# A change to a kernel

A Trainium2 kernel in raw Bass. Each change is traced through the code before it is run; then its result is given, and at the end why.

## The inputs

From the reference program:

~~~python
D_MODEL = 2048
BATCH = 1
SEQ = 256
DEPTH = 1
RET_HEADS = 8
RET_QK_DIM = 128
RET_V_DIM = 256
RET_QK_WIDTH = RET_HEADS * RET_QK_DIM
RET_V_WIDTH = RET_HEADS * RET_V_DIM
RET_CHUNK = 128
ROPE_BASE = 10000.0
S5_GROUP = 16
S5_WIDTH = D_MODEL // 2
S5_GROUPS = S5_WIDTH // S5_GROUP
S5_STATE = 64
DT_MIN = 1e-3
DT_MAX = 1e-1
D_FF = -(-8 * D_MODEL // (3 * 256)) * 256
NORM_EPS = 1e-6
GN_EPS = 1e-5
IN_SIZES = (RET_QK_WIDTH, RET_QK_WIDTH, RET_V_WIDTH, RET_V_WIDTH, S5_WIDTH, D_MODEL, D_MODEL)
IN_WIDTH = sum(IN_SIZES)
IN_SPLITS = tuple(int(s) for s in np.cumsum(IN_SIZES)[:-1])
BRANCH_WIDTH = D_MODEL // 2
N_BRANCH = 3
ATTN_HEAD_DIM = 128
ATTN_HEADS = BRANCH_WIDTH // ATTN_HEAD_DIM
ATTN_WIDTH = ATTN_HEADS * ATTN_HEAD_DIM
MOBA_BLOCK = 256
MOBA_TOPK = 3
QUERY_CHUNK = 64
GLA_HEADS = 4
GLA_VAL_DIM = BRANCH_WIDTH // GLA_HEADS
GLA_KEY_DIM = GLA_VAL_DIM // 2
GLA_KEY_WIDTH = GLA_HEADS * GLA_KEY_DIM
GLA_VAL_WIDTH = GLA_HEADS * GLA_VAL_DIM
CONV_K = 3
def setup_inputs(seed=0):
    out = dict(first_inputs(seed))
    for name, value in second_inputs(seed + 1).items():
        if name != "x":
            out[name + "_2"] = value
    return out
def setup_inputs(seed=0):
    import zlib
    import numpy as np
    out = dict(_drawn_inputs(seed))
    spreads = {}
    factors = {'ssm_a_re': 64.0,
     'norm1_w_2': 3.236,
     'gla_b_2': 8.0,
     'gla_norm_w_2': 40.344,
     'norm2_w_2': 16.528,
     'final_norm_w_2': 8.537}
    for name, (base, spread) in spreads.items():
        noise = np.random.default_rng([zlib.crc32(name.encode()), seed]).standard_normal(out[name].shape)
        drawn = base * np.exp(spread * noise) if base else spread * noise
        out[name] = __import__('jax').numpy.asarray(drawn.astype(out[name].dtype))
    for name, factor in factors.items():
        out[name] = (out[name] * factor).astype(out[name].dtype)
    return out
~~~

## The kernel

This version passes the check below. Parts that the changes do not touch are left out, as marked.

~~~python
from contextlib import ExitStack
import concourse.bass as bass
from concourse import mybir
F32 = mybir.dt.float32
F32R = mybir.dt.float32r
I32 = mybir.dt.int32
ALU = mybir.AluOpType
ACT = mybir.ActivationFunctionType
AX_X = mybir.AxisListType.X
P = 128
T = 256
D = 2048
KT = D // P
HALF = 1024 // P
FF = 5632 // P
HEADS = 8
GLA_HEADS = 4
V_DIM = 256
RANK = 16
GLA_CHUNKS = 4
S5_TILES = 32
LEVELS = 8
NORM_EPS = 1e-6
GN_EPS = 1e-5
QK_SCALE = 128.0 ** -0.5
GLA_TAU = 16.0
GELU_IN = (2.0 / 3.141592653589793) ** 0.5
GELU_CUBE = 0.044715
TURN_HI = 6.28125
TURN_LO = 0.0019353071795864769
TURN = TURN_HI + TURN_LO
PI_IN = 3.1415925
ROUND = 1.5 * 2.0 ** 23
SLOTS = 4
W, ADA = "w", "ada"
class Phase:
    def __init__(self, iters, blocks, outs, summed=False, beside=1):
        self.iters, self.blocks, self.outs, self.summed, self.beside = iters, blocks, outs, summed, beside
        self.opens = False
        self.tiles = [n for kind, n in blocks if kind == W]
        self.asides = len(blocks) - len(self.tiles)
        assert len(self.tiles) % SLOTS == 0 and outs % 2 == 0
        self.offsets = [sum(n for _, n in blocks[:j]) * P * P for j in range(len(blocks))]
        self.words = sum(n for _, n in blocks) * P * P
    def uses(self, g, m):
        return g * (len(self.tiles) // SLOTS) + (self.first_block // SLOTS + m // SLOTS + 1)
    def weight_count(self, g, m):
        return g * len(self.tiles) + (self.first_weight + m + 1)
    def out_count(self, g, o):
        return g * self.outs + (self.first_out + o + 1)
    def asides_in(self, k):
        return len(range(k, self.asides, self.beside))
    def aside_count(self, g, i):
        k = i % self.beside
        return g * self.asides_in(k) + (self.first_aside[k] + i // self.beside + 1)
    def tiles_of(self, m):
        return self.tiles[m] if m < len(self.tiles) else KT
# ... lines 58 to 91 left out
def one(n):
    return bass.ds(n, 1)
class Own:
    def __init__(self, eng, sem):
        self.eng, self.sem, self.base, self.per, self.g, self.k, self.shift = eng, sem, 0, 0, 0, 0, 0
    def enter(self, per, g, first=0):
        self.per, self.k = per, 0
        self.g, self.shift = (0, 0) if isinstance(g, int) else (g, first * per)
    def leave(self, times=1):
        assert self.k == self.per, f"{self.k} own steps, {self.per} were stated"
        self.base += self.per * times
        self.per = self.g = self.k = self.shift = 0
    def mark(self, ins):
        ins.then_inc(self.sem, 1)
        self.k += 1
        return self.g * self.per + (self.base + self.k - self.shift)
    def step(self, ins):
        self.eng.wait_ge(self.sem, self.mark(ins))
        if not self.per:
            self.leave_straight()
    def leave_straight(self):
        self.base, self.k = self.base + self.k, 0
def program(nc, dram, out):
    ph = schedule()
    with ExitStack() as ctx:
        def sb(stack, name, shape, dt=F32):
            return stack.enter_context(nc.sbuf_tensor(name, shape, dt))
        def sem(name):
            return ctx.enter_context(nc.semaphore(name))
# ... lines 121 to 127 left out
        half = [sb(ctx, f"half{i}", [P, T]) for i in range(2)]
        ident = sb(ctx, "ident", [P, P])
        ones = sb(ctx, "ones", [P, P])
        gains = sb(ctx, "gains_sb", [P, 7, KT])
        mod = sb(ctx, "mod", [P, 96])
        b_ada = sb(ctx, "b_ada_sb", [P, 96])
        gain = sb(ctx, "gain", [P, 4, KT])
        ada_sum = sb(ctx, "ada_sum", [P, 6])
# ... lines 136 to 144 left out
        with ExitStack() as block1:
            c_act = sb(block1, "c_act", [P, D])
            with ExitStack() as mixer:
                rope = sb(mixer, "rope_sb", [P, 2, T])
                lag = sb(mixer, "lag_sb", [P, T])
                log_g = sb(mixer, "log_g_sb", [P, HEADS])
# ... lines 151 to 162 left out
                u = sb(mixer, "u", [P, HALF, T])
                s5_a = sb(mixer, "s5_a_sb", [P, 3, S5_TILES])
                s5_d = sb(mixer, "s5_d_sb", [P, HALF])
                s5_p = sb(mixer, "s5_p", [P, S5_TILES, 4 * LEVELS + 3])
# ... lines 167 to 257 left out
                    mixed = sb(late, "mixed_split", [P, KT, 2 * T], F32R)
                    with ExitStack() as conv:
                        cb = sb(conv, "conv_b", [P, T])
                        cc = sb(conv, "conv_c", [P, T])
                        cu = sb(conv, "conv_u", [P, T])
                        cp = sb(conv, "conv_p", [P, T + 2])
                        cy = sb(conv, "conv_y", [P, T])
                    mg = [sb(late, f"mg{i}", [P, T]) for i in range(2)]
                    br = [sb(late, f"br{i}", [P, T]) for i in range(3)]
                    y_out = sb(late, "y_out", [P, T])
            with ExitStack() as ffn:
                f2 = sb(ffn, "ffn2_split", [P, FF, 2 * T], F32R)
                f2_a = [sb(ffn, f"ffn2_a{i}", [P, T]) for i in range(2)]
                f2_b = [sb(ffn, f"ffn2_b{i}", [P, T]) for i in range(2)]
                f2_t = [sb(ffn, f"ffn2_t{i}", [P, T]) for i in range(2)]
                y_down = sb(ffn, "y_down", [P, T])
        def bank(name):
            return ctx.enter_context(nc.psum_tensor(name, [P, 2 * T], F32))
        acc = [bank("acc0"), bank("acc1")]
        p_turn, p_score, p_o, p_norm, p_z, p_y = (bank(n) for n in ("p_turn", "p_score", "p_o", "p_norm", "p_z", "p_y"))
        raw_in = [sem(f"raw_in{s}") for s in range(SLOTS)]
        slot_free = [sem(f"slot_free{s}") for s in range(SLOTS)]
        hi_done, lo_done = sem("hi_done"), sem("lo_done")
        half_done, evac_done = sem("half_done"), sem("evac_done")
        c_in, x_in, start_in, late_in = sem("c_in"), sem("x_in"), sem("start_in"), sem("late_in")
        ones_set, part_done = sem("ones_set"), sem("part_done")
        c_tanh, c_done = sem("c_tanh"), sem("c_done")
        sq_done, sums_done, std_done = sem("sq_done"), sem("sums_done"), sem("std_done")
        sq_used = sem("sq_used")
        n_done, n_hi, h_done = sem("n_done"), sem("n_hi"), sem("h_done")
        dve_own, act_own, pool_own = sem("dve_own"), sem("act_own"), sem("pool_own")
        s5_trig, s5_params = sem("s5_trig"), sem("s5_params")
        s5_b_in = [sem(f"s5_b_in{i}") for i in range(2)]
        s5_c_in = [sem(f"s5_c_in{i}") for i in range(2)]
        z_done, x_half, x_ready = sem("z_done"), sem("x_half"), sem("x_ready")
        scan_core, scan_done, y_part = sem("scan_core"), sem("scan_done"), sem("y_part")
        s5_y_done, s5_sq, s5_in, s5_tanh, s5_m, s5_hi, s5_done = (
            sem(n) for n in ("s5_y_done", "s5_sq", "s5_in", "s5_tanh", "s5_m", "s5_hi", "s5_done"))
        R = {n: sem("ret_" + n) for n in ("rope", "decay", "turned", "scored", "v_n", "masked", "summed", "o", "mean",
                                          "dev", "sq", "var", "std", "tanh", "out", "hi", "done")}
        A = {n: sem("att_" + n) for n in ("turned", "scored", "v_n", "max", "exp", "p", "p_turned", "p_t", "summed",
                                          "hi", "done")}
        B = {n: sem("gla_" + n) for n in ("qk", "turned", "scored", "v_n", "intra", "kv", "s1", "states", "summed", "o",
                                          "var", "std", "tanh", "out", "hi", "done")}
        B0 = {n: sem("gate_" + n) for n in ("hi", "lo", "down", "half", "ad", "z", "zb", "abs", "ln", "log", "cum", "decays", "norm", "zero")}
        gr_tanh, gs_tanh, gb_tanh, mm_done, mm_hi, mm_split = (
            sem(n) for n in ("gr_tanh", "gs_tanh", "gb_tanh", "mm_done", "mm_hi", "mm_split"))
        m_done = sem("m_done")
        f_tanh, f_done, f_hi, f_split = sem("f_tanh"), sem("f_done"), sem("f_hi"), sem("f_split")
# ... lines 307 to 312 left out
        BY_POOL = {"glu": (0, 1), "out1": (1,), "ffa": (1,)}
        aside_mul, mod_done = [sem("aside_mul0"), sem("aside_mul1")], sem("mod_done")
        aside_after = {"glu": (s5_done, HALF), "ffa": (y_done, KT)}
        BY_PE = (0, 2, 4)
        block = ctx.enter_context(nc.Block())
        def opening(g):
            return isinstance(g, int) and g == 0
        def bodies(eng, p, first=0, last=0):
            for g in range(first):
                yield g
            if p.iters - last == first + 1:
                yield first
            elif p.iters - last > first:
                with eng.Fori(first, p.iters - last) as g:
                    yield g
            for g in range(p.iters - last, p.iters):
                yield g
# ... lines 330 to 333 left out
        def s5_due(name, g, m, lead=0):
            n = len(ph[name].tiles)
            due = []
            for i, at in enumerate(S5_Y):
                back = (at - lead) // n
                if (at - lead) % n == m and not (back and opening(g)):
                    due.append((i, 4 * (S5_FIRST[name] - back) + i))
            return due
        ret_flat = ret[:].rearrange("p h j c -> p (h j) c")
        gla_flat = o_gla[:].rearrange("p h j c -> p (h j) c")
        def pool_count(name, g, i):
            before = {"glu": (0, 0), "out1": (0, 8), "ffa": (0, 12)}[name]
            return ph[name].asides_in(i % 2) * g + (before[i % 2] + i // 2 + 1)
        @block.sync
        def _(sp):
            sp.dma_start(c_act[:], dram["c_rows"]).then_inc(c_in, 16)
            for name, p in ph.items():
                for g in bodies(sp, p, first=name == "ada"):
                    m = i = 0
                    for (kind, n), offset in zip(p.blocks, p.offsets):
                        src = dram["w_" + name][g, offset:offset + n * P * P].rearrange("(p c) -> p c", p=P)
                        if kind == W:
                            if not (p.summed and isinstance(g, int)):
# ... lines 357 to 374 left out
        def _(pe):
            mm = nc.tensor.matmul
            def product(p, g, o, pieces):
                count = p.out_count(g, o)
                dst = acc[o % 2]
                if not isinstance(count, int) or count > 2:
                    pe.wait_ge(evac_done, count - 2)
                for i, (m, t0, n, moving, k0) in enumerate(pieces):
# ... lines 383 to 385 left out
                    for t in range(n):
                        end = i == len(pieces) - 1 and t == n - 1
                        mm(dst[:], hi[s][:, t0 + t, :], moving[:, k0 + t, :], start=i == 0 and t == 0, stop=False,
                           skip_group_check=True)
                        ins = mm(dst[:, T:], lo[s][:, t0 + t, :], moving[:, k0 + t, 0:T], start=False, stop=end,
                                 skip_group_check=True)
                    if t0 + n == whole:
# ... lines 393 to 395 left out
            def opening_pair(p, ready):
                pe.wait_ge(lo_done, p.weight_count(0, 1))
                if p.first_out:
                    pe.wait_ge(evac_done, p.first_out)
                for t in range(KT):
                    pe.wait_ge(h_done, ready + t + 1)
                    for o in range(2):
                        mm(acc[o][:], hi[o][:, t, :], h[:, t, :], start=t == 0, stop=False, skip_group_check=True)
                        ins = mm(acc[o][:, T:], lo[o][:, t, :], h[:, t, 0:T], start=False, stop=t == KT - 1,
                                 skip_group_check=True)
                        if t == KT - 1:
                            ins.then_inc(slot_free[o], 1)
            def add_squares(stage):
                if stage:
                    pe.wait_ge(std_done, stage)
                for kt in range(KT):
                    pe.wait_ge(sq_done, KT * stage + kt + 1)
                    mm(p_norm[:, 0:T], ones[:], tile[kt % 2][:], start=kt == 0, stop=kt == KT - 1).then_inc(sq_used, 1)
            def add_features(stage):
                pe.wait_ge(sq_used, KT * (stage + 1))
                mm(p_norm[:, 0:T], ones[:], sq_sum[:], start=True, stop=True).then_inc(sums_done, 1)
            def s5_steps(name, g, m, tail=False):
                base = 4 * S5_FIRST[name]
                for i, tile in s5_due(name, g, m):
                    ut = g + tile // 4
                    pe.wait_ge(s5_c_in[i % 2], 32 * g + 16 * (tile // 2 + 1))
                    pe.wait_ge(scan_done, 4 * g + (tile + 1))
                    if i == 0 and not (isinstance(ut, int) and ut == 0):
                        pe.wait_ge(s5_y_done, ut)
                    for c in range(2):
                        ins = mm(p_y[:, 0:T], s5_c[i % 2][:, c, :], s5_x[i % 2][:, c, :], start=i == 0 and c == 0,
                                 stop=i == 3 and c == 1)
                    ins.then_inc(y_part, 1)
                if not tail and m in S5_Z:
                    i = S5_Z.index(m)
                    before = 4 * g + (base + i)
                    pe.wait_ge(s5_b_in[i % 2], 32 * g + 16 * (base // 2 + i // 2 + 1))
                    if not (isinstance(before, int) and before == 0):
                        pe.wait_ge(x_ready, before)
                    for c in range(2):
                        ins = mm(p_z[:, c * T:(c + 1) * T], s5_b[i % 2][:, c, :], u[:, g + S5_FIRST[name], :],
                                 start=True, stop=True)
                    ins.then_inc(z_done, 1)
            pe.wait_ge(ones_set, 2)
            pe.wait_ge(start_in, 16 * 8)
            add_squares(0)
            p = ph["u"]
            opening_pair(p, 0)
            for g in range(p.iters):
                for o in range(2 if g == 0 else 0, 4):
                    product(p, g, o, [(o, 0, 16, h, 0)])
            def ret_scores(g, i, n):
                pe.wait_ge(evac_done, ph["heads"].out_count(g, 6 * i - 3))
                for s in range(2):
                    for j in range(2):
                        ins = nc.tensor.transpose(p_turn[:, s * T + j * P:s * T + (j + 1) * P],
                                                  v_t[:, j, s * P:(s + 1) * P], ident[:])
                ins.then_inc(R["turned"], 1)
                pe.wait_ge(R["rope"], n)
                mm(p_score[:, 0:T], qk_rot[:, 1, 0:P], qk_rot[:, 0, :], start=True, stop=True)
                mm(p_score[:, T:T + P], qk_rot[:, 1, P:T], qk_rot[:, 0, P:T], start=True, stop=True).then_inc(R["scored"], 1)
            def ret_values(g, i, n):
                pe.wait_ge(R["v_n"], n)
                pe.wait_ge(R["masked"], n)
                for j in range(2):
                    mm(p_o[:, j * T:(j + 1) * T], v_n[:, 0, j * P:(j + 1) * P], scores[:, 0:T], start=True, stop=False)
                    ins = mm(p_o[:, j * T + P:(j + 1) * T], v_n[:, 1, j * P:(j + 1) * P], scores[:, T:T + P],
                             start=False, stop=True)
                ins.then_inc(R["summed"], 1)
            def ret_mean(g, i, n):
                pe.wait_ge(R["o"], n)
                mm(p_norm[:, 0:T], ones[:], o_t[:, 0, :], start=True, stop=False)
                mm(p_norm[:, 0:T], ones[:], o_t[:, 1, :], start=False, stop=True).then_inc(R["mean"], 1)
            def ret_var(g, i, n):
                pe.wait_ge(R["sq"], n)
                mm(p_norm[:, T:], ones[:], qk_sin[:, 0, :], start=True, stop=False)
                mm(p_norm[:, T:], ones[:], qk_sin[:, 1, :], start=False, stop=True).then_inc(R["var"], 1)
# ... lines 473 to 502 left out
            def full_width(p, pieces, stage):
                for g in bodies(pe, p):
                    for o in range(4):
                        product(p, g, o, pieces(o))
                add_features(stage)
            def narrow(moving):
                return lambda o: [(o, 0, 16, moving, 0)]
            def wide(moving):
                return lambda o: [(3 * o, 0, 16, moving, 0), (3 * o + 1, 0, 16, moving, 16), (3 * o + 2, 0, 12, moving, 32)]
# ... lines 512 to 514 left out
            def hidden(p, ready=None):
                if ready is not None:
                    opening_pair(p, ready)
                for g in bodies(pe, p, first=ready is not None):
                    for m in range(2 if ready is not None and opening(g) else 0, 8):
                        product(p, g, m, [(m, 0, 16, h, 0)])
# ... lines 521 to 525 left out
            def att_scores(g, i, n, par):
                pe.wait_ge(evac_done, ph["att"].out_count(g, 3 * i - 1))
                for s in range(2):
                    ins = nc.tensor.transpose(p_turn[:, s * P:(s + 1) * P], att_v[par][:, s * P:(s + 1) * P], ident[:])
                ins.then_inc(A["turned"], 1)
                for s in range(2):
                    ins = mm(p_score[:, s * T:(s + 1) * T], att_q[par][:, s * P:(s + 1) * P], att_k[par][:],
                             start=True, stop=True)
                ins.then_inc(A["scored"], 1)
            def att_turn(g, i, n, par):
                pe.wait_ge(A["p"], n)
                nc.tensor.transpose(p_z[:, 0:P], ex[:, 0, 0:P], ident[:])
                nc.tensor.transpose(p_z[:, P:T], ex[:, 1, 0:P], ident[:])
                nc.tensor.transpose(p_z[:, T:T + P], ex[:, 1, P:T], ident[:]).then_inc(A["p_turned"], 1)
            def att_values(g, i, n, par):
                pe.wait_ge(A["p_t"], n)
                pe.wait_ge(A["v_n"], n)
                mm(p_o[:, 0:T], av_n[:, 0, :], ex_t[:, 0:T], start=True, stop=False)
                mm(p_o[:, P:T], av_n[:, 1, :], ex_t[:, T:T + P], start=False, stop=True).then_inc(A["summed"], 1)
            def gate_down():
                pe.wait_ge(B0["lo"], 1)
                for k in range(KT):
                    mm(p_score[0:RANK, :], wa_hi[:, k, :], h[:, k, :], start=k == 0, stop=False, skip_group_check=True)
                    ins = mm(p_score[0:RANK, T:], wa_lo[:, k, :], h[:, k, 0:T], start=False, stop=k == KT - 1,
                             skip_group_check=True)
                ins.then_inc(B0["down"], 1)
            def gate_up():
                pe.wait_ge(B0["ad"], 1)
                for n in range(GLA_HEADS):
                    ins = mm((p_turn if n < 2 else p_o)[:, n % 2 * T:(n % 2 + 1) * T], gla_up[:, n * P:(n + 1) * P], gla_ad[:],
                             start=True, stop=True)
                ins.then_inc(B0["z"], 1)
# ... lines 558 to 572 left out
            def gla_scores(g, i, n, par):
                pe.wait_ge(evac_done, ph["gla"].out_count(g, 6 * i - 3))
                for s in range(2):
                    for j in range(2):
                        nc.tensor.transpose(p_turn[:, s * T + j * P:s * T + (j + 1) * P],
                                            gv_t[:, j, s * P:(s + 1) * P], ident[:])
                pe.wait_ge(B["qk"], n)
                for s in range(2):
                    ins = nc.tensor.transpose(p_z[:, s * P:(s + 1) * P], k_dec[:, s * P:(s + 1) * P], ident[:])
                ins.then_inc(B["turned"], 1)
                for s in range(2):
# ... lines 584 to 586 left out
            def gla_states(g, i, n, par):
                pe.wait_ge(B["v_n"], n)
                for c, dst in enumerate((p_y[:, 0:T], p_y[:, T:], p_z[:, T:])):
                    ins = mm(dst, k_dec_n[:, c, :], gv_n[:, c // 2, :], start=True, stop=True)
                ins.then_inc(B["kv"], 1)
            def gla_values(g, i, n, par):
                pe.wait_ge(B["intra"], n)
                pe.wait_ge(B["states"], n)
                for j in range(2):
                    for s in range(2):
                        mm(p_o[:, j * T + s * P:j * T + (s + 1) * P], gv_n[:, s, j * P:(j + 1) * P], intra[:, s, :],
                           start=True, stop=False)
                        for c in range(max(1, 2 * s), 2 * s + 2):
                            ins = mm(p_o[:, j * T + 64 * c:j * T + 64 * c + 64], state[c - 1][:, j * P:(j + 1) * P],
                                     q_in[par][:, 64 * c:64 * c + 64], start=False, stop=c == 2 * s + 1)
                ins.then_inc(B["summed"], 1)
            def gla_var(g, i, n, par):
                pe.wait_ge(B["o"], n)
                mm(p_norm[:, 0:T], ones[:], go_sq[:, 0, :], start=True, stop=False)
                mm(p_norm[:, 0:T], ones[:], go_sq[:, 1, :], start=False, stop=True).then_inc(B["var"], 1)
# ... lines 607 to 644 left out
        def _(act):
            run = nc.scalar.activation
            own = Own(act, act_own)
            COPY = ACT.Copy
            def split_hi(p, g, m):
                n, s = p.tiles_of(m), m % SLOTS
                act.wait_ge(raw_in[s], p.uses(g, m) * 16)
                run(hi[s][:, 0:n, :], raw[s][:, 0:n, :], COPY).then_inc(hi_done, 1)
            def half_out(p, g, o, m, part=None):
                s = m % SLOTS
                count = p.out_count(g, o)
                if part is None:
                    act.wait_ge(slot_free[s], p.uses(g, m))
                else:
                    act.wait_ge(part_done, part)
                if not isinstance(count, int) or count > 2:
                    act.wait_ge(evac_done, count - 2)
                run(half[o % 2][:], acc[o % 2][:, T:], COPY).then_inc(half_done, 1)
            def ahead(p, g, m, end=False):
                if not (end and m + 2 >= len(p.tiles) or p.opens and opening(g) and m < 2):
                    split_hi(p, g, m + 2)
            def evacuated(p, g, o):
                act.wait_ge(evac_done, p.out_count(g, o))
            def ada_aside(name, g, i, tile):
                k = i % 2
                buffer, count = aside[name][k], ph[name].aside_count(g, i)
                act.wait_ge(aside_mul[k], pool_count(name, g, i))
                run(buffer[:], buffer[:], COPY, accum_out=ada_sum[:, 5:6]).then_inc(aside_free[k], 1)
                act.wait_ge(aside_free[k], count)
                run(mod[:, one(tile)], ada_sum[:, 5:6], ACT.Identity, bias=b_ada[:, one(tile)], scale=0.5).then_inc(mod_done, 1)
            def square_of(stage, src, kt, par):
                n = kt + (16 * stage)
                if not isinstance(n, int) or n >= 2:
                    act.wait_ge(sq_used, n - 1)
                run(tile[par][:], src, ACT.Square).then_inc(sq_done, 1)
            def std_of(stage):
                if stage in BY_PE:
                    act.wait_ge(sq_used, KT * (stage + 1))
                else:
                    act.wait_ge(sums_done, len([n for n in range(stage + 1) if n not in BY_PE]))
                run(rstd[:], p_norm[:, 0:T], ACT.Sqrt, bias=eps[:, 0:1], scale=1.0 / D).then_inc(std_done, 1)
            def residual_squares(stage, updates):
                with act.Fori(0, KT // 8) as q:
                    for b in range(8):
                        act.wait_ge(y_done, 8 * q + (16 * updates + b + 1))
                        square_of(stage, x[:, 8 * q + b, :], 8 * q + b, b % 2)
            def split_h(stage, shift=None):
                with act.Fori(0, KT // 8) as q:
                    for b in range(8):
                        k = 8 * q + b
                        act.wait_ge(n_done, k + (16 * stage + 1))
                        if shift is None:
                            ins = run(h[:, k, 0:T], normed[:, k, T:], COPY)
                        else:
                            ins = run(h[:, k, 0:T], normed[:, k, T:], ACT.Identity, bias=mod[:, one(8 * q + (shift + b))])
                        ins.then_inc(n_hi, 1)
            def start():
                for dst, name in ((s5_a, "s5_a"), (gains, "gains"), (b_ada, "b_ada_c"), (ident, "identity"), (rope, "rope"),
                                  (lag, "lag"), (log_g, "log_g"), (s5_d, "s5_d")):
                    act.dma_start(dst[:], dram[name]).then_inc(start_in, 16)
                act.dma_start(s5_b[0][:], dram["s5_b"][0]).then_inc(s5_b_in[0], 16)
                act.wait_ge(c_in, 16)
                run(c_tanh_half[:], c_act[:], ACT.Tanh, scale=0.5).then_inc(c_tanh, 1)
                act.dma_start(x[:], dram["x_t"]).then_inc(x_in, 16)
                act.wait_ge(start_in, 16 * 8)
                run(s5_t[:, 0, :], s5_a[:, 2, :], ACT.Exp).then_inc(s5_trig, 1)
                act.wait_ge(s5_params, 1)
                run(s5_t[:, 1, :], s5_t[:, 1, :], ACT.Exp)
                own.step(run(s5_t[:, 4, :], s5_t[:, 3, :], ACT.Sin, scale=0.5))
                run(s5_t[:, 3, :], s5_t[:, 3, :], ACT.Sin).then_inc(s5_trig, 1)
                act.wait_ge(x_in, 16)
                for kt in range(KT):
                    square_of(0, x[:, kt, :], kt, kt % 2)
                act.wait_ge(ones_set, 2)
                std_of(0)
                split_hi(ph["u"], 0, 0)
                split_hi(ph["u"], 0, 1)
                split_hi(ph["u"], 0, 2)
                split_h(0, 0)
                split_hi(ph["u"], 0, 3)
            def s5_steps(name, g, m, early, tail=False, end=False):
                first = S5_FIRST[name]
                if early:
                    n = len(ph[name].tiles)
                    if not tail and (m + 1) % n in S5_Z and not (m + 1 == n and end):
                        i = S5_Z.index((m + 1) % n)
                        s = 4 * g + (4 * (first + (m + 1) // n) + i)
                        if not isinstance(s, int) or s >= 2:
                            act.wait_ge(z_done, s - 1)
                        act.dma_start(s5_b[i % 2][:], dram["s5_b"][s]).then_inc(s5_b_in[i % 2], 16)
                    for i, tile in s5_due(name, g, m, lead=1):
                        s = 4 * g + tile
                        if not isinstance(s, int) or s >= 2:
                            act.wait_ge(y_part, s - 1)
                        act.dma_start(s5_c[i % 2][:], dram["s5_c"][s]).then_inc(s5_c_in[i % 2], 16)
                    return
                if not tail and m in S5_Z:
# ... lines 742 to 841 left out
            def down(p, stage, y, blocks, updates=None):
                for g in bodies(act, p, last=updates == 3):
                    end = updates == 3 and isinstance(g, int)
                    for m in range(4 * blocks):
                        ahead(p, g, m, end)
                        if m % blocks == blocks - 1:
# ... lines 848 to 855 left out
                            square_of(stage, y[:, 4 * g + o, :], 4 * g + o, o % 2)
            def ffn(p, pair0, dst, first, a, t):
                for g in bodies(act, p, first=p.opens):
                    for i in range(4):
# ... lines 860 to 867 left out
                        act.wait_ge(f_done, 4 * g + (pair0 + i + 1))
                        run(dst[:, 4 * g + (first + i), 0:T], a[i % 2][:], COPY, scale=0.5).then_inc(f_hi, 1)
            down(ph["out1"], 1, y1, 1)
            split_hi(ph["ffa"], 0, 2)
# ... lines 872 to 878 left out
            down(ph["down1"], 3, y2, 3)
            for dst, name in ((wa_raw, "gla_down"), (ago, "ago"), (slopes, "slopes"), (causal, "chunk_causal"),
                              (carry, "chunk_carry"), (gla_up, "gla_up"), (gla_b, "gla_b"), (gla_norm, "gla_norm"),
                              (conv_w, "conv_w")):
                act.dma_start(dst[:], dram[name]).then_inc(late_in, 16)
            split_hi(ph["att"], 0, 2)
            std_of(3)
# ... lines 886 to 888 left out
            split_h(2)
            act.wait_ge(late_in, 16 * 9)
            run(wa_hi[:], wa_raw[:], COPY).then_inc(B0["hi"], 1)
            def gate_half():
                act.wait_ge(B0["down"], 1)
                run(gla_ad[:], p_score[0:RANK, T:], COPY).then_inc(B0["half"], 1)
# ... lines 895 to 1016 left out
        def _(dve):
# ... lines 1018 to 1020 left out
            MUL, ADD, SUB = ALU.mult, ALU.add, ALU.subtract
            def split_lo(p, g, m):
                n, s = p.tiles_of(m), m % SLOTS
                dve.wait_ge(hi_done, p.weight_count(g, m))
                tt(lo[s][:, 0:n, :], raw[s][:, 0:n, :], hi[s][:, 0:n, :], SUB).then_inc(lo_done, 1)
            def ahead(p, g, m, end=False):
                if not (end and m + 2 >= len(p.tiles) or p.opens and opening(g) and m < 2):
                    split_lo(p, g, m + 2)
            def evac(p, g, o, dst, own_use=False):
                count = p.out_count(g, o)
                dve.wait_ge(half_done, count)
                tt(dst, acc[o % 2][:, 0:T], half[o % 2][:], ADD).then_inc(evac_done, 1)
                if own_use:
                    dve.wait_ge(evac_done, count)
            def ada(weights, landed, done, count, i, tile):
                dve.wait_ge(landed, 16 * count)
                v.tensor_tensor_reduce(weights, weights, c_act[:], 1.0, 0.0, MUL, ADD, ada_sum[:, i:i + 1]).then_inc(done, 1)
                dve.wait_ge(done, count)
                own.step(stt(mod[:, one(tile)], ada_sum[:, i:i + 1], 0.5, b_ada[:, one(tile)], MUL, ADD))
            def ada_aside(name, g, i, tile):
                k = i % ph[name].beside
                ada(aside[name][k][:], aside_in[k], aside_free[k], ph[name].aside_count(g, i), i, tile)
            def one_plus(i, n, t0):
                own.step(stt(gain[:, i, :], mod[:, t0:t0 + KT], 1.0, gains[:, n, :], ADD, MUL))
            def gated(i, n, t0):
                own.step(tt(gain[:, i, :], mod[:, t0:t0 + KT], gains[:, n, :], MUL))
            def inverse_std(stds):
                dve.wait_ge(std_done, stds)
                own.step(v.reciprocal(rstd[:], rstd[:]))
            def norm(stage, stds, by, shift=None):
                inverse_std(stds)
                def scaled(k):
                    stt(normed[:, k, T:], x[:, k, :], by(k), rstd[:], MUL, MUL).then_inc(n_done, 1)
                def split(k, shift_at):
                    dve.wait_ge(n_hi, k + (16 * stage + 1))
                    if shift is None:
                        ins = tt(h[:, k, T:], normed[:, k, T:], h[:, k, 0:T], SUB)
                    else:
                        ins = stt(h[:, k, T:], normed[:, k, T:], mod[:, one(shift_at)], h[:, k, 0:T], ADD, SUB)
                    ins.then_inc(h_done, 1)
                LEAD, STEP = 2, 7
# ... lines 1062 to 1069 left out
            def residual(y, i, stds):
                inverse_std(stds)
                with dve.Fori(0, KT // 4) as q:
# ... lines 1073 to 1081 left out
                    own.leave(KT // 4)
            def s5_angles():
                def half_op(dst, src, s1, op0, s2=None, op1=None):
                    own.step(v.tensor_scalar(dst, src, s1, s2, op0) if op1 is None else
                             v.tensor_scalar(dst, src, s1, s2, op0, op1))
                dve.wait_ge(s5_trig, 1)
                t = [s5_t[:, n, :] for n in range(12)]
                tt(t[1], s5_a[:, 0, :], t[0], MUL)
                own.step(tt(t[2], s5_a[:, 1, :], t[0], MUL))
                half_op(t[5], t[2], 1.0 / TURN, MUL)
                half_op(t[5], t[5], ROUND, ADD)
                half_op(t[5], t[5], -ROUND, ADD)
                own.step(stt(t[3], t[5], -TURN_HI, t[2], MUL, ADD))
                own.step(stt(t[3], t[5], -TURN_LO, t[3], MUL, ADD))
                v.tensor_scalar(t[3], t[3], PI_IN, -PI_IN, ALU.min, ALU.max).then_inc(s5_params, 1)
            def s5_powers():
                t = [s5_t[:, n, :] for n in range(12)]
                a_re, a_im = s5_a[:, 0, :], s5_a[:, 1, :]
                dve.wait_ge(s5_trig, 2)
                own.step(tt(t[5], t[4], t[4], MUL))
                own.step(v.tensor_scalar(t[5], t[5], -2.0, 1.0, MUL, ADD))
                power = [[s5_p[:, :, 4 * k + c] for c in range(4)] for k in range(LEVELS)]
                re, im, _, _ = power[0]
                tt(re, t[1], t[5], MUL)
                tt(im, t[1], t[3], MUL)
                tt(t[6], a_re, a_re, MUL)
                own.step(tt(t[7], a_im, a_im, MUL))
                own.step(tt(t[6], t[6], t[7], ADD))
                own.step(v.reciprocal(t[6], t[6]))
                own.step(v.tensor_scalar(t[7], re, -1.0, None, ADD))
                tt(t[8], t[7], a_re, MUL)
                tt(t[9], im, a_im, MUL)
                tt(t[10], im, a_re, MUL)
                own.step(tt(t[11], t[7], a_im, MUL))
                tt(t[8], t[8], t[9], ADD)
                own.step(tt(t[10], t[10], t[11], SUB))
                tt(s5_p[:, :, 32], t[8], t[6], MUL)
                own.step(stt(s5_p[:, :, 33], t[8], -1.0, t[6], MUL, MUL))
                own.step(stt(s5_p[:, :, 34], t[10], -1.0, t[6], MUL, MUL))
                for k in range(LEVELS):
                    re, im, neg, again = power[k]
                    v.tensor_scalar(neg, im, -1.0, None, MUL)
                    ins = v.tensor_copy(again, re)
                    if k + 1 < LEVELS:
                        tt(t[5], re, re, MUL)
                        tt(t[6], im, im, MUL)
                        own.step(stt(power[k + 1][1], re, 2.0, im, MUL, MUL))
                        own.step(tt(power[k + 1][0], t[5], t[6], SUB))
                ins.then_inc(s5_params, 1)
            v.memset(ones[:], 1.0).then_inc(ones_set, 1)
            v.memset(eps[:, 0:1], NORM_EPS)
            v.memset(eps[:, 1:2], GN_EPS).then_inc(ones_set, 1)
            dve.wait_ge(c_tanh, 1)
            own.step(stt(c_act[:], c_tanh_half[:], 1.0, c_act[:], ADD, MUL))
            s5_angles()
            p = ph["ada"]
            for g in bodies(dve, p, first=1):
                own.enter(4, g, first=1)
                for j in range(4):
                    ada(raw[j][:].rearrange("p k c -> p (k c)"), raw_in[j], slot_free[j], p.uses(g, j), j, 4 * g + j)
                own.leave(1 if isinstance(g, int) else p.iters - 1)
                if isinstance(g, int):
                    s5_powers()
            one_plus(0, 0, KT)
            split_lo(ph["u"], 0, 0)
            split_lo(ph["u"], 0, 1)
            norm(0, 1, lambda k: gain[:, 0, one(k)], 0)
            split_lo(ph["u"], 0, 2)
            split_lo(ph["u"], 0, 3)
            p = ph["u"]
            for g in range(p.iters):
                for o in range(4):
                    ahead(p, g, o)
                    if o >= 2:
                        ada_aside("u", g, o - 2, 2 * g + (2 * KT + o - 2))
                    evac(p, g, o, u[:, 4 * g + o, :])
            def carry_on(xs, now, to, frm):
                re, neg_im = xs[:, 0, :], xs[:, 1, :]
                stt(re[:, to], re[:, frm], now[:, 0:1], re[:, to], MUL, ADD)
                own.step(stt(neg_im[:, to], neg_im[:, frm], now[:, 0:1], neg_im[:, to], MUL, ADD))
                stt(re[:, to], neg_im[:, frm], now[:, 1:2], re[:, to], MUL, ADD)
                return stt(neg_im[:, to], re[:, frm], now[:, 2:3], neg_im[:, to], MUL, ADD)
            def s5_last(name, g, m):
                for i, tile in s5_due(name, g, m, lead=1):
                    dve.wait_ge(scan_core, 4 * g + (tile + 1))
                    carry_on(s5_x[i % 2], s5_now[i % 2], slice(2, T, 2), slice(1, T - 1, 2)).then_inc(scan_done, 1)
            def s5_steps(name, g, m, tail=False):
                first = S5_FIRST[name]
                if not tail and m in S5_Z:
                    i = S5_Z.index(m)
                    s = 4 * g + (4 * first + i)
                    dve.wait_ge(x_half, s + 1)
                    xs, now = s5_x[i % 2], s5_now[i % 2]
                    stt(xs[:, 0, :], p_z[:, 0:T], now[:, 32:33], xs[:, 0, :], MUL, ADD)
                    own.step(stt(xs[:, 1, :], p_z[:, T:], now[:, 33:34], xs[:, 1, :], MUL, ADD))
                    carry_on(xs, now, slice(1, T, 2), slice(0, T, 2)).then_inc(x_ready, 1)
                if (S5_TILES // HALF - 1) in [i for i, _ in s5_due(name, g, m)]:
                    ahead_by = s5_due(name, g, m)[0][1] // 4
                    ut = g + ahead_by
                    dve.wait_ge(y_part, 4 * g + 4 * (ahead_by + 1))
                    stt(s5_y[:], u[:, ut, :], s5_d[:, one(ut)], p_y[:, 0:T], MUL, ADD).then_inc(s5_y_done, 1)
# ... lines 1183 to 1189 left out
            def pair(m):
                return m.unsqueeze(1).to_broadcast([P, 2, T])
            def ret_before(r, g, i, n):
                if r == 2:
                    dve.wait_ge(R["mean"], n)
                    stt(o_t[:], pair(p_norm[:, 0:T]), -1.0 / V_DIM, o_t[:], MUL, ADD).then_inc(R["dev"], 1)
                elif r == 5:
                    dve.wait_ge(R["std"], n)
                    own.step(v.reciprocal(std[:], std[:]))
                    own.step(tt(o_t[:], o_t[:], pair(std[:]), MUL))
                    tt(o_t[:], o_t[:], g_act[:], MUL).then_inc(R["out"], 1)
            def ret_after(r, g, i, n):
                if r == 0:
                    dve.wait_ge(R["scored"], n)
                    dve.wait_ge(R["decay"], n)
                    stt(scores[:], p_score[:, 0:384], QK_SCALE, scores[:], MUL, MUL).then_inc(R["masked"], 1)
                    dve.wait_ge(R["tanh"], n)
                    stt(g_act[:], g_act[:], 1.0, g_t[:], ADD, MUL)
                elif r == 5:
                    dve.wait_ge(R["hi"], n)
                    done = ret[:, 2 * g + i - 1, :, :]
                    stt(done[:, :, T:], o_t[:], 0.5, done[:, :, 0:T], MUL, SUB).then_inc(R["done"], 1)
            def rotate():
                tt(qk_rot[:], qk[:], pair(rope[:, 0, :]), MUL)
                for half_at, other in ((slice(0, 64), slice(64, P)), (slice(64, P), slice(0, 64))):
                    ins = tt(qk_sin[half_at], qk[other], rope[other, 1, :].unsqueeze(1).to_broadcast([64, 2, T]), MUL)
                own.step(ins)
                tt(qk_rot[:], qk_rot[:], qk_sin[:], ADD).then_inc(R["rope"], 1)
            ADA_AT = [1, 3, 6, 8, 10]
            p = ph["heads"]
            for g in bodies(dve, p, first=1):
                prev = [not opening(g), True]
                own.enter(2 + len(ADA_AT) + 4 * 3 + 1 + 2 * sum(prev), g, first=1)
                for m in range(12):
# ... lines 1224 to 1230 left out
                    if prev[i]:
                        ret_before(r, g, i, n)
                    dst = (qk[:, 0, :], qk[:, 1, :], v_t[:, 0, :], v_t[:, 1, :], g_t[:, 0, :], g_t[:, 1, :])[r]
                    if r == 2 and prev[i]:
                        dve.wait_ge(R["turned"], n)
                    evac(p, g, m, dst, own_use=r == 1)
                    if r == 1:
                        rotate()
# ... lines 1239 to 1303 left out
            norm(1, 3, lambda k: gain[:, 2, one(k)], 3 * KT)
            def ffn(name, pair0, dst, first, a, b, t, with_ada=False):
                p = ph[name]
                for g in bodies(dve, p, first=p.opens):
                    own.enter(4 + 2 * with_ada, g, first=p.opens)
                    for i in range(4):
# ... lines 1310 to 1319 left out
                        dve.wait_ge(f_hi, f + (pair0 + 1))
                        stt(dst[:, f + first, T:], a[i % 2][:], 0.5, dst[:, f + first, 0:T], MUL, SUB).then_inc(f_split, 1)
                    own.leave(1 if p.opens and opening(g) else p.iters - p.opens)
            ffn("ffa", 0, f1, 0, f1_a, f1_b, f1_t, with_ada=True)
# ... lines 1324 to 1334 left out
            split_lo(ph["att"], 0, 3)
            norm(2, 5, lambda k: gains[:, 4, one(k)])
            dve.wait_ge(late_in, 16 * 9)
            dve.wait_ge(B0["hi"], 1)
            tt(wa_lo[:], wa_raw[:], wa_hi[:], SUB).then_inc(B0["lo"], 1)
            v.tensor_scalar(gla_norm[:], gla_norm[:], 0.5, None, MUL).then_inc(B0["norm"], 1)
            def gate_sum():
                dve.wait_ge(B0["half"], 1)
                tt(gla_ad[:], p_score[0:RANK, 0:T], gla_ad[:], ADD).then_inc(B0["ad"], 1)
            def gate_log():
                dve.wait_ge(B0["zb"], 1)
                stt(a_out[:], a_in[:], -1.0, a_in[:], MUL, ALU.max).then_inc(B0["abs"], 1)
                dve.wait_ge(B0["ln"], 1)
                own.step(stt(a_in[:], a_in[:], 0.0, a_out[:], ALU.min, SUB))
                for n in range(GLA_HEADS):
                    ins = v.tensor_tensor_scan(log_a[:, n, :], carry[:], a_in[:, n, :], 0.0, MUL, ADD)
                own.step(ins)
                ends = log_a[:].rearrange("p n (c t) -> p n c t", c=GLA_CHUNKS)[:, :, :, 63]
                v.tensor_scalar(a_last[:], ends, 1.0 / GLA_TAU, None, MUL).then_inc(B0["cum"], 1)
            def att_before(r, g, i, n):
                if r == 1:
                    dve.wait_ge(A["exp"], n)
                    own.step(v.reciprocal(sm[:, 3, :], sm[:, 2, :]))
                    for s in range(2):
                        ins = v.tensor_scalar(ex[:, s, :], ex[:, s, :], sm[:, 3, s:s + 1], None, MUL)
                    ins.then_inc(A["p"], 1)
            def att_after(r, g, i, n):
                if r == 0:
                    dve.wait_ge(A["scored"], n)
                    slope = slopes[:, one(4 * g + i - 1)]
                    own.step(stt(pre[:].rearrange("p s t -> p (s t)"), ago[:].rearrange("p s t -> p (s t)"), slope, p_score[:],
                                 MUL, ADD))
                    own.step(v.tensor_reduce(sm[:, 0, :], pre[:], AX_X, ALU.max))
                    v.tensor_scalar(sm[:, 1, :], sm[:, 0, :], -QK_SCALE, None, MUL).then_inc(A["max"], 1)
                elif r == 2:
                    dve.wait_ge(A["hi"], n)
                    done = o_att[:, 4 * g + i - 1, :]
                    tt(done[:, T:], p_o[:, 0:T], done[:, 0:T], SUB).then_inc(A["done"], 1)
# ... lines 1373 to 1393 left out
            def gla_before(r, g, i, n):
                if r == 5:
                    dve.wait_ge(B["std"], n)
                    own.step(v.reciprocal(go_rstd[:], go_std[:]))
                    own.step(tt(go[:], go[:], pair(go_rstd[:]), MUL))
                    tt(go[:], go[:], gr_act[:], MUL).then_inc(B["out"], 1)
# ... lines 1400 to 1418 left out
            for g in bodies(dve, p, first=1):
                prev = [not opening(g), True]
                own.enter(3 * sum(prev) + 3 * opening(g), g, first=1)
                for m in range(12):
# ... lines 1423 to 1427 left out
                    if prev[i]:
                        gla_before(r, g, i, n)
                        if r == 2:
                            dve.wait_ge(B["turned"], n)
                    dst = (gq[:], gk[:], gv_t[:, 0, :], gv_t[:, 1, :], gr_t[:, 0, :], gr_t[:, 1, :])[r]
                    evac(p, g, m, dst, own_use=r == 1)
                    if r == 1:
                        stt(q_in[i][:], gq[:], QK_SCALE, a_in[:, n, :], MUL, MUL)
# ... lines 1436 to 1491 left out
            def into_residual(name, y, updates, blocks, last=0):
                p = ph[name]
                for g in bodies(dve, p, last=last):
                    for m in range(4 * blocks):
                        ahead(p, g, m, last and isinstance(g, int))
                        if m % blocks == blocks - 1:
                            o = m // blocks
                            d = 4 * g + o
                            evac(p, g, o, y[:], own_use=True)
                            tt(x[:, d, :], x[:, d, :], y[:], ADD).then_inc(y_done, 1)
                            dve.wait_ge(y_done, d + (16 * updates + 1))
# ... lines 1503 to 1509 left out
            for kt in range(KT):
                stt(x[:, kt, :], x[:, kt, :], gains[:, 6, kt:kt + 1], rstd[:], MUL, MUL).then_inc(out_ready, 1)
        @block.gpsimd
        def _(pool):
            tt = nc.gpsimd.tensor_tensor
            own = Own(pool, pool_own)
            def clear_sum(stage):
                if stage:
                    pool.wait_ge(std_done, stage)
                own.step(nc.gpsimd.memset(sq_sum[:], 0.0))
            def add_square(count, b):
                pool.wait_ge(sq_done, count)
                tt(sq_sum[:], sq_sum[:], tile[b][:], ALU.add).then_inc(sq_used, 1)
                pool.wait_ge(sq_used, count)
            def sum_squares(stage):
                clear_sum(stage)
                with pool.Fori(0, KT // 4) as q:
                    for b in range(4):
                        add_square(4 * q + (KT * stage + b + 1), b % 2)
            def ada_aside(name, g, i):
                buffer, k = aside[name][i % 2], i % 2
                pool.wait_ge(aside_in[k], 16 * ph[name].aside_count(g, i))
                tt(buffer[:], buffer[:], c_act[:], ALU.mult).then_inc(aside_mul[k], 1)
            RUN = 16
# ... lines 1534 to 1574 left out
def weight_tiles(w, col):
    return w[:, col:col + P].reshape(-1, P, P).transpose(1, 0, 2)
def columns(v):
    return v.reshape(-1, P).T
def layouts(i):
# ... lines 1580 to 1583 left out
    def put(name, blocks):
        p = ph[name]
        flat = np.empty((p.iters, p.words), np.float32)
        it = iter(blocks)
        for g in range(p.iters):
            for off, (kind, n) in zip(p.offsets, p.blocks):
                flat[g, off:off + n * P * P] = next(ada if kind == ADA or p.summed else it).reshape(-1)
        assert next(it, None) is None
        out["w_" + name] = flat
    ada = iter(a["w_ada"][0].T.reshape(96, P, D))
    w_in, w2 = a["w_in"][0], a["w_in_2"][0]
    Q, K, V, G, U, GR, GS = 0, 1024, 2048, 4096, 6144, 7168, 9216
# ... lines 1596 to 1609 left out
    def down(w):
        for d in range(KT):
            t = weight_tiles(w, P * d)
            yield t[:, 0:16]
            yield t[:, 16:32]
            yield t[:, 32:44]
# ... lines 1616 to 1622 left out
    def mix():
        ba, bg, bc = a["w_br_attn_2"][0], a["w_br_gla_2"][0], a["w_br_conv_2"][0]
        for d in range(KT):
            yield weight_tiles(w2, MG + D + P * d)
            yield weight_tiles(w2, MG + 2 * D + P * d)
            yield np.concatenate([weight_tiles(ba, P * d), weight_tiles(bg, P * d)], 1)
            yield weight_tiles(bc, P * d)
# ... lines 1630 to 1638 left out
    def states(v):
        return v.reshape(S5_TILES, P).T
# ... lines 1641 to 1675 left out
def kernel(**inputs):
    import numpy as np
    from concourse import bacc
    from concourse.bass_utils import run_bass_kernel_spmd
    nc = bacc.Bacc("TRN2", target_bir_lowering=False, num_devices=1, dynamic_dma_scratch_size=1024)
    arrays = layouts(inputs)
    dram = {k: nc.dram_tensor(k, v.shape, mybir.dt.from_np(v.dtype), kind="ExternalInput").ap() for k, v in arrays.items()}
    out = nc.dram_tensor("out_t", (KT, P, T), F32, kind="ExternalOutput").ap()
    program(nc, dram, out)
    r = run_bass_kernel_spmd(nc, [arrays], core_ids=[0])
    return np.ascontiguousarray(r.results[0]["out_t"].reshape(D, T).T)[None]
~~~

## The check

Each version is built for the chip and then run in the instruction-level simulator with its race detector on. The run must end, and the outputs must be finite and agree with the reference within bounds. A version can fail by a data race, a semaphore race, a deadlock, NaN or inf, wrong values, a read of memory that it has not written, or a refusal by the build. The simulator fills memory that was never written with NaN and refuses most reads of bytes that still belong to an earlier tile.

## Change 1, to the kernel above

~~~diff
--- before.py
+++ after.py
@@ -1133,7 +1133,6 @@
             v.memset(eps[:, 1:2], GN_EPS).then_inc(ones_set, 1)
             dve.wait_ge(c_tanh, 1)
             own.step(stt(c_act[:], c_tanh_half[:], 1.0, c_act[:], ADD, MUL))
-            s5_angles()
             p = ph["ada"]
             for g in bodies(dve, p, first=1):
                 own.enter(4, g, first=1)
@@ -1141,7 +1140,7 @@
                     ada(raw[j][:].rearrange("p k c -> p (k c)"), raw_in[j], slot_free[j], p.uses(g, j), j, 4 * g + j)
                 own.leave(1 if isinstance(g, int) else p.iters - 1)
                 if isinstance(g, int):
-                    s5_powers()
+                    s5_angles()
             one_plus(0, 0, KT)
             split_lo(ph["u"], 0, 0)
             split_lo(ph["u"], 0, 1)
@@ -1155,6 +1154,8 @@
                     if o >= 2:
                         ada_aside("u", g, o - 2, 2 * g + (2 * KT + o - 2))
                     evac(p, g, o, u[:, 4 * g + o, :])
+                if g == 0:
+                    s5_powers()
             def carry_on(xs, now, to, frm):
                 re, neg_im = xs[:, 0, :], xs[:, 1, :]
                 stt(re[:, to], re[:, frm], now[:, 0:1], re[:, to], MUL, ADD)
~~~

### Trace

1. The hunks, in order.
 - Hunk 1 removes `s5_angles()` between the `c_act` step and the `ada` loop. It touches `s5_t` planes 0, 1, 2, 3, 5, and semaphores `s5_trig`, `s5_params`, `dve_own`.
 - Hunk 2 puts `s5_angles()` where `s5_powers()` stood, after the straight pass g = 0 of `ada`.
 - Hunk 3 puts `s5_powers()` inside the `u` loop, after the four outputs of g = 0. It touches `s5_t`, `s5_p` [P, 32, 35], `s5_trig`, `s5_params`, `dve_own`.

2. How often does each moved block run? In `bodies(dve, p, first=1)` the value 0 is yielded as an int and the rest through `Fori`. So `isinstance(g, int)` holds once, unless only one further iteration remained. The `u` phase has 8 output tiles at 4 per g, so g is 0 and 1 in a Python loop, and `g == 0` is true once. Each block is emitted once.

3. Does the later `s5_angles` close a cycle with ScalarE? ScalarE does Tanh, which raises `c_tanh`, then waits for `start_in` 128 and raises `s5_trig` to 1, then stops at `act.wait_ge(s5_params, 1)`. VectorE now needs `c_tanh` 1, then for `ada` g = 0 it waits `dve.wait_ge(landed, 16 * count)` on four raw slots. Those are DMA loads from sync, queued after `c_act`; the first use of a slot has no earlier user to free it. Each product raises `slot_free[j]` on VectorE itself. Nothing there needs `s5_params`, so VectorE reaches `s5_angles`, finds `s5_trig` 1, and raises `s5_params` to 1.

4. Then ScalarE performs the Exp and both Sin and raises `s5_trig` to 2, followed by the squares of x and `std_of(0)`. VectorE runs the remaining `ada` trips, then `one_plus`, `split_lo(…, 0, 0)` and `norm(0, …)`. These need `hi_done` and `std_done`, which ScalarE gives without any printed wait for `s5_params` 2. The printed part of `start()` has only the wait for 1.

5. Are the own counts still right? At g = 0, `enter(4, 0, first=1)` gives shift 0, and `leave(1)` adds 4 to base. `s5_angles` runs with `per` 0, so each step calls `leave_straight` and base grows by one per step. Its six steps replace those of `s5_powers` in that place. At loop trip g = 1 the mark is 1·4 + base + k − 4 = base + k, whatever base is. At g = 2 it is four more, matching the increments. After the loop, base grows by 4·(iters − 1).

6. In `u`, is `s5_powers` outside an `enter`? The loop has no `enter`, and `ada_aside` there also uses straight steps. So `per` is 0 and the waits match the increments of VectorE alone.

7. Within `s5_powers`, are operands ordered across the move? It reads t[1], t[3], t[4], made by ScalarE, after `dve.wait_ge(s5_trig, 2)`. The increment to 2 sits on the last Sin, behind the Exp on t[1] on a FIFO queue; t[4] was waited on by ScalarE's own step. t[5] is rewritten after its last `s5_angles` reader, with waits in between. The Trainium skill's Vector engine page says the pipeline drain does not make a same-engine read safe without a semaphore; the block carries its steps unchanged, and its first dependent reads follow them. Its first new neighbour, `evac(p, 0, 3, …)`, touches `u`, `acc` and `half` only.

8. Can `u` hang before g = 0 ends? VectorE waits `half_done` 1 to 4. ScalarE's `half_out` needs `evac_done` up to 2, and the PE's `product` likewise. For g = 1, output count 7 waits `evac_done` 5, which VectorE raises after `s5_powers`. That is a delay, not a cycle. Whether ScalarE waits for `s5_params` 2 between `start()` and these outputs is not printed.

9. Is `s5_t` reused by a later tile before `s5_powers` reads it? Its allocation is left out. A ScalarE write belonging to `heads` comes after `half_out` of count 7 and 8 if program order follows the phases, hence after evac 5 and after `s5_powers`. For writes by GpSimd or by DMA the deciding lines are left out.

10. Is `s5_p` read before it is complete? The final increment of `s5_params` to 2 remains on the last copy. Printed S5 work uses `s5_now` copies and sits in `s5_steps` of phases after `u`; on VectorE it follows in the same queue. The line that fills `s5_now` is left out, so its wait cannot be quoted.

11. No printed line yields a fault: counts, cross-engine waits and first reads all close. The riskiest access is `s5_powers` reading `s5_t` so late, closed against ScalarE by `dve.wait_ge(s5_trig, 2)` and the `evac_done` back-pressure. The residual risk is unseen reuse of `s5_t`, or an unseen consumer of `s5_params`. The forecast is a pass.

Verdict before the run: it passes the check (chance of passing: 79 in 100).

### Result

The version failed with a data race.

~~~text
RaceCondition: Single-core race (core 0)
READ(b_ada_sb) without proper synchronization with prior op WRITE(b_ada_sb) that updates start_in to 48, but this READ only waited on start_in >= 0. The prior op is SDMA packets on HWDGE queue of Activation (qActDynamicHW) engines 0,1,2,3,4,5,6,7,8,9,10,11,12,13,14,15 (#2 on engine 0).
Prior Instruction I-9788 : ACT DMACopy out=[dt.float32@b_ada_sb_set:[[96, 128], [1, 96]]] in=[dt.float32@b_ada_c_set:[[96, 128], [1, 96]]] queue=qActDynamicHW mode=Copy oob_is_err=True cce_op=AluOpType.bypass single_packet=False ant_dge_precooked=True  update:S[start_in]+=16
Current Instruction I-13704 : DVE TensorScalarPtr wait:S[slot_free0]>=1 out=[dt.float32@mod_set:[[96, 128], [1, 1]]] in=[dt.float32@ada_sum_set:[[6, 128], [1, 1]], 0.5, dt.float32@b_ada_sb_set:[[96, 128], [1, 1]]] op0=AluOpType.mult reverse0=False op1=AluOpType.add reverse1=False apply_transpose=False is_tensor_scalar_addr=False is_scalar_tensor_tensor=True is_tensor_tensor_scan=False negate_second_output=False  update:S[dve_own]++1
~~~

## Trying a fix

VectorE's I-13704 reads `b_ada` while its DMA on the Activation queue, the third of eight in `start()`, which brings `start_in` to 48, is uncovered: the reader waited for `start_in` 0. Its wait for `slot_free0` 1 is only for VectorE's own product. This is the `stt` inside `ada`, at g = 0. Before the change, `s5_angles()` stood ahead of that loop. Its `dve.wait_ge(s5_trig, 1)` covered the load, because ScalarE raises `s5_trig` after waiting for `start_in` 128. Hunk 1 removed that cover, and hunk 2 restores it only after the four reads. A repair can cover the load before the loop. A direct wait there for all eight loads leaves both moved blocks in place. `one_plus` reads `gains` after `s5_angles()`, so it needs nothing more.

~~~diff
--- before.py
+++ after.py
@@ -1134,4 +1134,5 @@
             dve.wait_ge(c_tanh, 1)
             own.step(stt(c_act[:], c_tanh_half[:], 1.0, c_act[:], ADD, MUL))
+            dve.wait_ge(start_in, 16 * 8)
             p = ph["ada"]
             for g in bodies(dve, p, first=1):
~~~

The total of 128 needs all eight loads, so every `b_ada` read in `ada` follows its data. ScalarE issues those loads without needing anything from the `ada` loop, so the wait closes no cycle, and it changes no own count. The remaining risk is a second fault hidden by the first: a left-out consumer of `s5_p` or a left-out reuse of `s5_t` that relied on the early `s5_powers()`. The printed lines show neither, so a pass is likelier. Chance of passing: 82 in 100.

The patched version passed the check.

The run confirms that the new wait cures the fault with both moved blocks in place; the patched version was not run on a chip. It orders somewhat more than `b_ada` needs: the first `ada` pass cannot overlap the other seven loads. The kernel before the change had that order too, through `dve.wait_ge(s5_trig, 1)` in `s5_angles()`. A count of 48 would not single out the third load. `dve.wait_ge(s5_trig, 1)` at the same place would also serve, but would add the Exp to the wait.

## Why change 1 failed

The deciding rule is in the Trainium skill's DMA page: the completion semaphore is the ordering that a kernel author has, and only its full count shows that the data landed. Before the change, that order reached VectorE's `ada` reads through ScalarE. The wait on `c_tanh` cannot carry it, since that Tanh follows `c_in` alone and precedes the `start_in` wait.

A chip would be exposed too: if the bias load landed late, `mod` would be computed from stale bytes. How often that would happen was not measured.

The trace in hindsight. Step 3 went wrong by omission. It listed what `ada` g = 0 waits for and checked those waits only for a cycle. It did not ask who loads `b_ada`, which the last line of `ada` reads.

The same step wrote that ScalarE "waits for `start_in` 128 and raises `s5_trig` to 1". It did not note that the removed block held VectorE's only printed wait downstream of those loads before `ada`. Step 7 covered the operands that ScalarE makes for the moved `s5_powers` and step 10 its consumers, but no step covered what the code now running earlier reads.

Step 11 therefore said wrongly that "counts, cross-engine waits and first reads all close", and took the late read of `s5_t` for the riskiest access. The deciding order was that of the early `b_ada` read. The recounts in steps 2, 5 and 8 hold.

To carry over. When a block containing a wait is moved later, list every earlier access that the wait ordered, directly or through other engines, DMA loads included. Then check that each operand of the code that now runs ahead of the wait is still ordered by some other wait.
